# A change to a kernel

A Trainium2 kernel in Tile. Each change is traced through the code before it is run; then its result is given, and at the end why.

## The inputs

From the reference program:

~~~python
D_MODEL = 1024
BATCH = 1
SEQ = 1024
DEPTH = 1
N_META = 16
SSD_HEAD_DIM = 64
SSD_INNER = D_MODEL
SSD_HEADS = SSD_INNER // SSD_HEAD_DIM
SSD_GROUPS = 2
SSD_STATE = 128
SSD_CONV = 4
CHUNK = 128
SB_HEAD_DIM = 64
SB_WIDTH = D_MODEL
SB_HEADS = SB_WIDTH // SB_HEAD_DIM
Q_BLOCK = 128
MIX_WIDTH = SSD_INNER + SB_WIDTH
D_FF = 256 * ((8 * D_MODEL // 3 + 255) // 256)
FFN_CONV = 3
EPS = 1e-6
XBC_WIDTH = SSD_INNER + 2 * SSD_GROUPS * SSD_STATE
OFF_Z = 0
OFF_XBC = OFF_Z + SSD_INNER
OFF_DT = OFF_XBC + XBC_WIDTH
OFF_Q = OFF_DT + SSD_HEADS
OFF_K = OFF_Q + SB_WIDTH
OFF_V = OFF_K + SB_WIDTH
IN_COLS = OFF_V + SB_WIDTH
D_MIX = D_MODEL
NORM_EPS = 1e-6
GLA_HEADS = 4
GLA_DK = 64
GLA_DV = 128
GLA_KW = GLA_HEADS * GLA_DK
GLA_VW = GLA_HEADS * GLA_DV
GLA_GATE_RANK = 16
GLA_TAU = 16.0
GLA_CHUNK = 64
RWKV_HEAD = 64
RWKV_W = D_MIX - GLA_VW
RWKV_HEADS = RWKV_W // RWKV_HEAD
RWKV_DECAY_RANK = 64
RWKV_A_RANK = 64
RWKV_GN_EPS = 64e-5
GLA_IN = sum(GLA_SPLITS)
def setup_inputs(seed=0):
    out = dict(first_inputs(seed))
    for name, value in second_inputs(seed + 1).items():
        if name != "x":
            out[name + "_2"] = value
    return out
def setup_inputs(seed=0):
    import zlib
    import numpy as np
    out = dict(_drawn_inputs(seed))
    spreads = {}
    factors = {'ssd_conv_b': 5.757,
     'ffn_conv_b': 8.0,
     'gla_gate_bias_2': 5.15,
     'gla_norm_w_2': 4.399,
     'rwkv_w_up_2': 5.16,
     'rwkv_a0_2': 6.796,
     'rwkv_k_k_2': 15.944,
     'rwkv_k_a_2': 3.761,
     'rwkv_ln_w_2': 4.801,
     'rwkv_ln_b_2': 22.3}
    for name, (base, spread) in spreads.items():
        noise = np.random.default_rng([zlib.crc32(name.encode()), seed]).standard_normal(out[name].shape)
        drawn = base * np.exp(spread * noise) if base else spread * noise
        out[name] = __import__('jax').numpy.asarray(drawn.astype(out[name].dtype))
    for name, factor in factors.items():
        out[name] = (out[name] * factor).astype(out[name].dtype)
    return out
~~~

## The kernel

This version passes the check below. Parts that the changes do not touch are left out, as marked.

~~~python
from contextlib import ExitStack
import numpy as np
import concourse.bass as bass
import concourse.tile as tile
from concourse import mybir
F32 = mybir.dt.float32
F32R = mybir.dt.float32r
AF = mybir.ActivationFunctionType
ALU = mybir.AluOpType
PSUM = bass.MemoryType.PSUM
D = 1024
SEQ = 1024
META = 16
L = META + SEQ
SKIP = 14
NY = L - SKIP
KD = 8
NT = 9
TW = 114
T0 = 128
GW = 342
# ... lines 22 to 24 left out
TOFF = [0] + [T0 + TW * i for i in range(NT - 1)]
TLEN = [T0] + [TW] * (NT - 1)
PIECES = [(0, 356), (356, 342), (698, 342)]
PN = [(0, 342), (342, 342), (684, 342)]
PQ = [(0, 340), (340, 342), (682, 342)]
BLOCKS = {356: 4, 342: 3, 340: 4}
# ... lines 31 to 38 stand in the diff
def _vec(name, n):
    global NVEC
    VECS[name] = (NVEC, n)
    NVEC += n
for _n, _c in (
    ("mix_pre_g", 8), ("ssd_norm_g", 8), ("sb_norm_g", 8), ("mix_post_g", 8),
# ... lines 45 to 49 left out
    ("ln_w", 4), ("ln_b", 4), ("gla_b", 2), ("gla_g", 1),
# ... lines 51 to 70 left out
class K:
    def __init__(self, ctx, tc, io, dump=None, stop=None):
        self.ctx, self.tc, self.nc, self.io = ctx, tc, tc.nc, io
        self.dump = dump or (lambda *a: None)
# ... lines 75 to 79 left out
    def t(self, pool, shape, tag, dt=F32, bufs=None):
        kw = {} if bufs is None else {"bufs": bufs}
        return pool.tile(list(shape), dt, tag=tag, name=self.nm(tag), **kw)
    def ps(self, tag):
        g = "mm" if tag == "mm" else "x"
        return self.pp.tile([128, 512], F32, tag=g, name=self.nm(tag), bufs=2 if g == "mm" else 6)
    def vec(self, name, i):
        return self.V[:, VECS[name][0] + i : VECS[name][0] + i + 1]
    def setup(self):
        ctx, tc, nc = self.ctx, self.tc, self.nc
        self.cp = ctx.enter_context(tc.tile_pool(name="cp", bufs=1))
        self.wp = ctx.enter_context(tc.tile_pool(name="wp", bufs=2))
# ... lines 92 to 97 left out
        self.ident = self.t(c, [128, 128], "ident")
# ... lines 99 to 110 left out
    def split(self, hi, lo, src):
        self.nc.scalar.activation(hi, src, AF.Copy)
        self.nc.vector.tensor_tensor(lo, src, hi.bitcast(F32), ALU.subtract)
    def weight(self, src, m=128, kd=KD, pool=None, tag="whi", tag2="wlo", bufs=2):
        nc = self.nc
        pool = pool or self.wp
        raw = self.t(self.wp, [128, kd, m], "wraw", bufs=WRAW)
        nc.sync.dma_start(out=raw, in_=src[:, :kd, :])
        hi = self.t(pool, [128, kd, m], tag, F32R, bufs=bufs)
        lo = self.t(pool, [128, kd, m], tag2, F32R, bufs=bufs)
        self.split(hi, lo, raw)
        return hi, lo
# ... lines 123 to 125 left out
    def mm3_g(self, out, w, xh, xl, cols):
        nc = self.nc
        wh, wl = w
# ... lines 129 to 135 left out
    def piece_g(self, w, i, evac, m=128, skip=0, tag="mm"):
        hi, lo = self.a[i]
        n = hi.shape[2] - (0 if i else skip)
        ps = self.ps(tag)
# ... lines 140 to 142 left out
        for _ in self.piece_g(*a, **k):
            pass
    def project_g(self, w, evac, m=128, skip=0, fine=False):
        for i in range(3):
            g = self.piece_g(w, i, evac, m, skip)
            if fine:
                yield from g
            else:
                for _ in g:
                    pass
            yield
    @staticmethod
    def robin(*gens):
        live = list(gens)
# ... lines 157 to 165 left out
    def weave(main, fill, rate):
        due = 0.0
        for _ in main:
# ... lines 169 to 172 left out
        for _ in fill:
            pass
    def rinv_c(self, pool, accs, nt, w, width, tag="ri_s"):
        nc = self.nc
        ps = self.ps("tr")
        for i in range(nt):
            for j, acc in enumerate(accs):
                nc.tensor.matmul(
                    ps[:w, i : i + 1], acc[:, i * w : (i + 1) * w], self.ones[:, 0:1],
                    start=j == 0, stop=j == len(accs) - 1,
                )
        s = self.t(pool, [128, 16], tag)
        v = self.t(self.cp, [128, 16], "ri_v")
        a = self.t(self.cp, [128, 16], "ri_a")
        v, s, a = (x[:w, :nt] for x in (v, s, a))
        nc.vector.tensor_scalar(v, ps[:w, :nt], 1.0 / width, EPS, ALU.mult, ALU.add)
        self.rsqrt(s, v, a)
        return s
    def rinv_b(self, pool, s):
        nc = self.nc
        w, nt = s.shape
        R = self.t(pool, [128, nt * w], "ri_R")
        per = 512 // w
        for j in range(0, nt, per):
            n = min(per, nt - j)
            pr = self.ps("tr")
            for i in range(n):
                nc.tensor.matmul(
                    pr[:, i * w : (i + 1) * w], s[:, j + i : j + i + 1].to_broadcast([w, 128]),
                    self.ident[:w, :w], start=True, stop=True,
                )
            nc.scalar.activation(R[:, j * w : (j + n) * w], pr[:, : n * w], AF.Copy)
        return R
    def rinv(self, pool, accs, nt, w, width):
        return self.rinv_b(pool, self.rinv_c(self.cp, accs, nt, w, width))
    def sumsq(self, pool, acc, src, first, eng=None):
# ... lines 209 to 211 left out
        else:
            sq = self.t(pool, list(acc.shape), "sq", bufs=1)
# ... lines 214 to 217 left out
    def normalise(self, pool, i, k, src, g, R):
        nc = self.nc
        hi, lo = self.a[i]
# ... lines 221 to 223 left out
    def norm_in(self, p):
        nc = self.nc
        slots = [("yg", 2), ("yg", 2), ("sz", 2), ("sz", 2), ("xdt", 1), ("xds", 1), ("prev", 1)]
        for i, (o, n) in enumerate(PIECES):
# ... lines 228 to 236 left out
            R = self.rinv(p, accs, nb, n // nb, D)
# ... lines 238 to 241 left out
    def ssd(self):
        nc, tc = self.nc, self.tc
        with ExitStack() as st:
            p1 = st.enter_context(tc.tile_pool(name="s1", bufs=1))
            p = st.enter_context(tc.tile_pool(name="s2", bufs=1))
            ident = self.ident
# ... lines 248 to 259 left out
            def conv_tile(j, out):
# ... lines 261 to 263 left out
                def ev(i, ps):
# ... lines 265 to 273 left out
            def bc(g, Bf, C):
# ... lines 275 to 278 left out
                for cs in ((0,), (1, 2, 3, 4), (5, 6, 7, 8)):
                    pt = self.ps("tr")
                    pc = self.ps("sc")
                    n = TLEN[cs[0]]
                    lo = SKIP if cs[0] == 0 else 0
# ... lines 284 to 306 left out
            pt = self.ps("tr")
# ... lines 308 to 319 left out
            pa = self.ps("tr")
            pe = self.ps("tr")
# ... lines 322 to 337 left out
                ph = self.ps("tr")
# ... lines 339 to 368 left out
            def process(hp):
# ... lines 370 to 373 left out
                for cs in ((0,), (1, 2, 3, 4), (5, 6, 7, 8)):
                    pt = self.ps("tr")
# ... lines 376 to 390 left out
                    pst = self.ps("tr")
# ... lines 392 to 408 left out
                        pb = self.ps("sc")
# ... lines 410 to 446 left out
    def attention(self):
        nc, tc = self.nc, self.tc
        with ExitStack() as st:
            p1 = st.enter_context(tc.tile_pool(name="t1", bufs=1))
            p = st.enter_context(tc.tile_pool(name="t2", bufs=1))
            ident = self.ident
# ... lines 453 to 456 left out
            def proj(hp):
                s2 = {}
                qkv[hp] = s2
                for a, nmx in enumerate("qk"):
                    w = self.weight(self.io["w_in"][W1_QKV + 3 * hp + a])
                    hi = self.t(p, [128, L], nmx + "h", F32R)
                    lo = self.t(p, [128, L], nmx + "l", F32R, bufs=2 if nmx == "k" else 1)
                    def ev(i, ps):
                        o, n = PIECES[i]
                        self.split(hi[:, o : o + n], lo[:, o : o + n], ps)
                    yield from self.project_g(w, ev, fine=True)
                    second = lo if nmx == "q" else hi
                    for b in range(2):
                        s = self.t(p, [128, L], f"s{nmx}{b}", F32R, bufs=2)
                        for half, src in ((b, hi), (1 - b, second)):
                            nc.sync.dma_start(
                                out=s[64 * half : 64 * half + 64, :].bitcast(F32), in_=src[64 * b : 64 * b + 64, :].bitcast(F32)
                            )
                        s2[nmx, b] = s
                s2["kl"] = lo
                w = self.weight(self.io["w_in"][W1_QKV + 3 * hp + 2])
                vf = self.t(p, [128, L], "vf")
                s2["v"] = vf
                def evv(i, ps):
                    o, n = PIECES[i]
                    nc.scalar.activation(vf[:, o : o + n], ps, AF.Copy)
                yield from self.project_g(w, evv, fine=True)
            units = [(b, g, q) for g in range(3) for q in range(g, -1, -1) for b in range(2)]
            held, pvs, carry, os, v2s = {}, {}, {}, {}, {}
            def values(hp):
                vf = qkv[hp]["v"]
                v2 = v2s[0] = self.t(p, [128, NT, 2, 128], "v2", F32R)
                for cs in ((0,), (1, 2, 3, 4), (5, 6, 7, 8)):
                    pt = self.ps("tr")
# ... lines 491 to 510 left out
                ps = self.ps("sc")
# ... lines 512 to 532 left out
            def turn(hp, u, k):
# ... lines 534 to 537 left out
                pt = self.ps("tr")
# ... lines 539 to 541 left out
                wh = self.t(p, [128, GW], "wh", F32R, bufs=WB)
                wl = self.t(p, [128, GW], "wl", F32R, bufs=WB)
                cs = slice(TW * i0, GW)
                self.split(wh[:n, cs], wl[:n, cs], pt[:n, cs])
                return wh, wl, n, j, cs
            def value(hp, u, k, w):
                b, g, q = u
                wh, wl, n, j, cs = w
# ... lines 550 to 563 left out
                if b == 1:
                    cs = slice(GW * g, GW * g + GW)
# ... lines 566 to 599 left out
            def norm_piece(i, src, r, g, rest=1):
                R = self.rinv_b(p, r)
# ... lines 602 to 608 left out
            def y_ssd():
                for i in range(3):
                    yield from norm_piece(i, self.d_yg, self.r_ssd[:, 3 * i : 3 * i + 3], "ssd_norm_g", Y_REST)
                def out(m):
                    w = self.weight(self.io["w_out"][0, m])
                    def ev(i, ps):
# ... lines 615 to 641 left out
            with tc.manual_schedule(engines={mybir.EngineType.PE}):
                due = 0.0
# ... lines 644 to 650 left out
    def load_act(self, pool, src, n, tag="ld", bufs=2):
        x = self.t(pool, [128, n], tag, bufs=bufs)
        self.nc.sync.dma_start(out=x, in_=src)
        return x
    def residual(self, pool, i, x, gname, R, res, dst, skip, gnext):
# ... lines 656 to 667 left out
        R = self.rinv(pool, accs, nb, n // nb, D)
# ... lines 669 to 673 left out
    def mix(self):
        nc, tc = self.nc, self.tc
        with tc.tile_pool(name="m1", bufs=1) as p, tc.tile_pool(name="m2", bufs=1) as p2:
# ... lines 677 to 701 left out
    def ffn(self):
        nc, tc = self.nc, self.tc
        p2 = [(512 * i, 512) for i in range(2)]
        with ExitStack() as st:
# ... lines 706 to 740 left out
            for ci, ch in enumerate(chunks):
# ... lines 742 to 748 left out
                def down(i, m, w, acc=None):
                    o, n = PQ[i]
                    wh, wl = w
# ... lines 752 to 768 left out
                def last(i):
                    n = PQ[i][1]
                    accs = [self.t(p, [128, n], f"pacc{j}") for j in range(2)]
                    for m in range(8):
                        if i == 0:
                            w = self.t(p_, [128, 2, nk, 128], slots[m][0], F32R, bufs=slots[m][1])
                            raw = self.t(self.wp, [128, nk, 128], "wraw", bufs=WRAW)
# ... lines 776 to 784 left out
                for i, (o, n) in enumerate(PQ):
# ... lines 786 to 788 left out
                    rest = self.residual(
                        p, i, f[i], "ffn_post_g", self.R, lambda m, s=slice(o, o + n): self.d_h1[m][:, s],
                        lambda m, s=slice(o, o + n): self.d_h2[m][:, s], 0, "norm_w_2",
                    )
                for _ in rest:
                    pass
    def layer2(self):
        nc, tc = self.nc, self.tc
        ident = self.ident
        with ExitStack() as st:
            pc = st.enter_context(tc.tile_pool(name="l2c", bufs=1))
            wua = self.t(pc, [128, 512], "wua")
            nc.sync.dma_start(out=wua, in_=self.io["w_ua"])
            gup = self.t(pc, [16, 256], "gup")
            nc.sync.dma_start(out=gup, in_=self.io["gate_up"])
            omu = self.t(pc, [128, 13], "omu")
            mu0 = VECS["mu"][0]
            nc.vector.tensor_scalar(omu, self.V[:, mu0 : mu0 + 13], -1.0, 1.0, ALU.mult, ALU.add)
            rst = self.t(pc, [128, 8, 64], "rst")
            nc.gpsimd.memset(rst, 1.0)
            nc.gpsimd.memset(rst[:, :, 0:1], 0.0)
# ... lines 810 to 814 left out
            nc.gpsimd.tensor_copy(id2[0:64, :], ident[0:64, 0:64])
            nc.gpsimd.tensor_copy(id2[64:128, :], ident[64:128, 64:128])
            msk = self.t(pc, [128, 128], "msk")
            for r in range(2):
                rows = slice(64 * r, 64 * r + 64)
                nc.gpsimd.tensor_copy(msk[rows, 0:64], self.tri[rows, 64 * r : 64 * r + 64])
                nc.gpsimd.tensor_tensor(msk[rows, 64:128], msk[rows, 0:64], id2[rows, :], ALU.subtract)
            xt0 = self.t(pc, [128, 8, 32], "xt0")
            nc.sync.dma_start(out=xt0, in_=self.io["xt0"])
            self.l2 = dict(xt0=xt0, wua=wua, gup=gup, omu=omu, rst=rst, bo=bo, id2=id2, msk=msk)
# ... lines 825 to 859 stand in the diff
                try:
                    next(g)
                except StopIteration:
                    return
            yield
    @staticmethod
    def multi(main, *sides):
        due = [0.0] * len(sides)
        for _ in main:
            for i, (g, rate) in enumerate(sides):
                due[i] += rate
                while due[i] >= 1.0:
                    due[i] -= 1.0
                    next(g, None)
    def need(self, *tiles):
        while not self.ready.issuperset(tiles):
            next(self.fill)
    def fills(self):
        nc = self.nc
        p = self.l2p
        d_u = self.d_u
        omu = self.l2["omu"]
        def raw(ti, fn=AF.Copy, m=128):
            dst = self.d_glr if ti is None else d_u[ti]
            w = self.weight(self.io["w_glr"] if ti is None else self.io["w_in2"][ti], m)
            def ev(i, ps):
                o, n = PQ[i]
# ... lines 887 to 893 stand in the diff
            last = [self.t(p, [128, 1], f"last{i}", bufs=2) for i in range(2)]
            mu = self.vec("mu", mi)
            def ev(i, ps):
                o, n = PQ[i]
                t = self.t(p, [128, GW], "fillt", bufs=1)
                nc.scalar.activation(t[:, :n], ps, AF.Copy, scale=omu[:, mi : mi + 1])
                x = self.t(p, [128, GW], "fill", bufs=2)
                nc.vector.scalar_tensor_tensor(x[:, 1:n], ps[:, 0 : n - 1], mu, t[:, 1:n], ALU.mult, ALU.add)
                if i < 2:
                    nc.vector.tensor_copy(last[i], ps[:, n - 1 : n])
                if i == 0:
                    nc.gpsimd.tensor_copy(x[:, 0:1], t[:, 0:1])
                else:
                    nc.vector.scalar_tensor_tensor(x[:, 0:1], last[i - 1], mu, t[:, 0:1], ALU.mult, ALU.add)
# ... lines 908 to 914 stand in the diff
            for ti in (17 + pr, 19 + pr, 21 + 2 * pr, 22 + 2 * pr):
                yield from raw(ti)
            for b in range(2):
                yield from raw(25 + 2 * pr + b, AF.Silu)
        yield from mixed(0, 12)
        for pr in range(4):
# ... lines 921 to 972 stand in the diff
            yield
        R = self.rinv(p, accs, 4, 128, D)
        yield
        for m in range(8):
            d = xs[m // 4][:, m % 4, :]
            nc.vector.scalar_tensor_tensor(d, d, self.vec("final_norm_w_2", m), R, ALU.mult, ALU.mult)
            nc.sync.dma_start(out=self.io["out"][m][:, s], in_=d)
            yield
    def rw_prep(self, p, job, J):
        nc = self.nc
        pr, hf = job
        L2 = self.l2
        ident, rst, bo, id2, msk, wua = self.ident, L2["rst"], L2["bo"], L2["id2"], L2["msk"], L2["wua"]
        NU, NCH, HT = 16, 8, 512
        T = lambda shape, tag, bufs=1: self.t(p, shape, tag, bufs=bufs)
        o = HT * hf
        hs = slice(o, o + HT)
        c3 = lambda x: x.rearrange("p (c t) -> p c t", t=64)
        self.need(0, 1 + 3 * pr, 2 + 3 * pr, 3 + 3 * pr)
        wa = T([128, HT], "wa")
        nc.sync.dma_start(out=wa, in_=self.d_u[0][:, hs])
        k0 = T([128, HT], "k0", RWB)
        r0 = T([128, HT], "r0", RWB)
        PRV = T([128, NCH, 192], "PRV")
        v3 = PRV[:, :, 128:192]
        nc.sync.dma_start(out=k0, in_=self.d_u[1 + 3 * pr][:, hs])
        nc.sync.dma_start(out=r0, in_=self.d_u[2 + 3 * pr][:, hs])
        nc.sync.dma_start(out=v3, in_=c3(self.d_u[3 + 3 * pr][:, hs]))
        lw = T([128, HT], "lw")
        a = T([128, HT], "a")
        for j, (dst, bias) in enumerate(((lw, "w0"), (a, "a0"))):
            ps = self.ps("sc")
            rows = slice(64 * j, 64 * j + 64)
# ... lines 1006 to 1010 left out
        D65 = T([128, NCH, 65], "D65")
        nc.gpsimd.memset(D65[:, :, 0:1], 1.0)
        nc.scalar.activation(D65[:, :, 1:65], c3(lw), AF.Exp)
        Di = T([128, NCH, 64], "Di")
        nc.scalar.activation(Di, c3(lw), AF.Exp, scale=-1.0)
        DC = T([128, NCH, 1], "DC", 2)
        nc.gpsimd.tensor_copy(DC, D65[:, :, 64:65])
        yield
        QC = T([128, NCH, 128], "QC")
        sq = T([128, HT], "mxt", 1)
        nc.scalar.activation(sq, k0, AF.Square, scale=self.vec("k_k", pr))
        pn = self.ps("tr")
        for i in range(4):
            nc.tensor.matmul(pn[:, 2 * i : 2 * i + 2], sq[:, 128 * i : 128 * i + 128], bo[:, 0:128:64], start=True, stop=True)
# ... lines 1025 to 1028 left out
        pk = self.ps("tr")
        for i in range(4):
            for b in range(2):
                nc.tensor.matmul(
                    pk[64 * b : 64 * b + 64, 128 * i : 128 * i + 128],
                    ss[:, 2 * i + b : 2 * i + b + 1].to_broadcast([128, 64]), ident, start=True, stop=True,
                )
        kk = T([128, HT], "lw")
        nc.vector.scalar_tensor_tensor(kk, k0, self.vec("k_k", pr), pk, ALU.mult, ALU.mult)
        t = T([128, HT], "mxt", 1)
        nc.vector.tensor_scalar(t, a, 1.0, self.vec("k_a", pr), ALU.subtract, ALU.mult)
        nc.vector.scalar_tensor_tensor(k0, t, 1.0, k0, ALU.add, ALU.mult)
        nc.vector.tensor_tensor(PRV[:, :, 64:128], c3(kk), D65[:, :, 0:64], ALU.mult)
        nc.vector.tensor_tensor(PRV[:, :, 0:64], c3(r0), D65[:, :, 1:65], ALU.mult)
        yield
# ... lines 1044 to 1050 stand in the diff
        for q in range(0, NU, 4):
            ps = self.ps("sc")
            for i in range(4):
                b, c = divmod(q + i, 8)
                rows = slice(64 * b, 64 * b + 64)
                nc.tensor.matmul(ps[:, 128 * i : 128 * i + 128], QC[rows, c, :], PRV[rows, c, 0:128], start=True, stop=True)
            p3 = ps.rearrange("p (u t) -> p u t", u=4)
            nc.vector.tensor_tensor(AB[:, q : q + 4, :], p3[:, :, 64:128], msk[:, None, 64:128].to_broadcast([128, 4, 64]), ALU.mult)
            nc.vector.tensor_tensor(SB[:, q : q + 4, 64:128], p3[:, :, 0:64], msk[:, None, 0:64].to_broadcast([128, 4, 64]), ALU.mult)
            yield
        dA = self.t(self.dr, [2, 32, NU, 32], "dA", bufs=2)
        XA = T([128, 32, 32], "XA", 2)
        for k in range(2):
            rows = slice(32 * k, 32 * k + 32)
            nc.sync.dma_start(out=dA[k], in_=AB[rows, :, 32 * k : 32 * k + 32])
            for g in range(4):
                nc.sync.dma_start(out=XA[64 * k + 16 * g : 64 * k + 16 * g + 16], in_=dA[k].rearrange("i u t -> u i t"))
        hat = QC
        nc.gpsimd.tensor_tensor(hat, QC, DC.to_broadcast([128, NCH, 128]), ALU.mult)
        RG = T([128, NCH, 128], "RG", 2)
        nc.gpsimd.tensor_tensor(
            RG[:, :, 0:64], id2[:, None, :].to_broadcast([128, NCH, 64]), DC.to_broadcast([128, NCH, 64]), ALU.mult
        )
        nc.gpsimd.tensor_copy(RG[:, :, 64:128], PRV[:, :, 0:64])
        nc.vector.scalar_tensor_tensor(r0, r0, self.vec("r_k", pr), k0, ALU.mult, ALU.mult)
        pbn = self.ps("sc")
        nc.tensor.matmul(pbn, bo, r0, start=True, stop=True)
        bv = T([128, NCH, 64], "bv", 2)
        nc.vector.tensor_tensor(bv, v3, c3(pbn), ALU.mult)
        yield
        for q in range(0, NU, 8):
            pa = self.ps("tr")
            pb = self.ps("tr")
# ... lines 1084 to 1091 left out
        for q in range(0, NU, 8):
            ps = self.ps("sc")
            for i in range(8):
                nc.tensor.matmul(ps[0:64, 64 * i : 64 * i + 64], AB[64:128, q + i, :], PBV[64:128, q + i, 0:64], start=True, stop=True)
            nc.scalar.activation(PBV[0:64, q : q + 8, 64:128], ps[0:64].rearrange("p (u t) -> p u t", u=8), AF.Copy)
            yield
        J.update(SB=SB, AB=AB, PBV=PBV, XA=XA, RG=RG, bv=bv)
    def rw_solve(self, p, J):
        nc = self.nc
        L2 = self.l2
        NU = 16
        T = lambda shape, tag, bufs=1: self.t(p, shape, tag, bufs=bufs)
        AB, XA = J["AB"], J["XA"]
        XT = T([128, 8, 32], "XT")
        nc.gpsimd.tensor_copy(XT, L2["xt0"])
        for i in range(31):
            n = i // 4 + 1
            sh = [128, n, 31 - i]
            xm = T([128, 8 * 31], "XM", 1)
            m_ = xm[:, : n * (31 - i)].rearrange("p (j t) -> p j t", j=n)
            nc.vector.tensor_tensor(
                m_, XA[:, i : i + 1, i + 1 :].to_broadcast(sh), XT[:, :n, i : i + 1].to_broadcast(sh), ALU.mult
            )
            d = XT[:, :n, i + 1 :]
            nc.vector.tensor_tensor(d, d, m_, ALU.subtract)
            if i % 3 == 2:
                yield
        dT = self.t(self.dr, [2, 32, NU, 32], "dT", bufs=2)
        TT = T([64, NU, 64], "TT")
        TZ = XA[0:64, 0:NU, :]
        nc.gpsimd.memset(TT[32:64, :, 0:32], 0.0)
        for k in range(2):
# ... lines 1124 to 1130 stand in the diff
        for i in range(NU):
            nc.tensor.matmul(ps[32:64, 32 * i : 32 * i + 32], AB[0:32, i, 32:64], TZ[0:32, i, :], start=True, stop=True)
        nc.scalar.activation(TZ[32:64], ps[32:64].rearrange("p (u t) -> p u t", t=32), AF.Copy)
        yield
        ps = self.ps("sc")
        for i in range(NU):
            nc.tensor.matmul(ps[0:32, 32 * i : 32 * i + 32], TZ[32:64, i, :], TT[32:64, i, 32:64], start=True, stop=True)
        nc.scalar.activation(TT[0:32, :, 32:64], ps[0:32].rearrange("p (u t) -> p u t", t=32), AF.Copy, scale=-1.0)
        yield
        J["TT"] = TT
    def rw_chain(self, p, job, J):
        nc = self.nc
        pr, hf = job
        ident = self.ident
        NU, NCH, HT = 16, 8, 512
        T = lambda shape, tag, bufs=1: self.t(p, shape, tag, bufs=bufs)
        hs = slice(HT * hf, HT * hf + HT)
        SB, AB, PBV, TT, RG, bv = (J[n] for n in ("SB", "AB", "PBV", "TT", "RG", "bv"))
        if hf == 0:
# ... lines 1150 to 1153 left out
        self.need(13 + pr)
        sg = T([128, HT], "sg")
        nc.sync.dma_start(out=sg, in_=self.d_u[13 + pr][:, hs])
        W = AB[0:64]
        for q in range(0, NU, 8):
            ps = self.ps("sc")
# ... lines 1160 to 1165 left out
            for z in range(2):
                p3 = ps[64 * z : 64 * z + 64].rearrange("p (u t) -> p u t", u=4)
                us_ = slice(q + 4 * z, q + 4 * z + 4)
                nc.scalar.activation(W[:, us_, :], p3[:, :, 0:64], AF.Copy)
                nc.vector.tensor_scalar(PBV[0:64, us_, 0:64], p3[:, :, 64:128], -1.0, None, ALU.mult)
            yield
        for q in range(0, NCH, 4):
            ps = self.ps("sc")
# ... lines 1174 to 1178 left out
            nc.vector.tensor_tensor(RG[:, q : q + 4, :], RG[:, q : q + 4, :], p3, ALU.subtract)
            yield
        Y = T([128, 4, 128], "Y")
        for c in range(NCH):
            Mn = T([128, 64], "M", 2)
            for b in range(2):
                ps = self.ps("sc")
                rows = slice(64 * b, 64 * b + 64)
                u_ = 8 * b + c
                nc.tensor.matmul(ps[:, 0:64], SB[:, u_, :], PBV[:, u_, 0:64], start=True, stop=False)
                nc.tensor.matmul(ps[:, 0:64], RG[rows, c, :], M[rows, :], start=False, stop=True)
# ... lines 1190 to 1196 stand in the diff
        nc.vector.tensor_reduce(mean, Y2, axis=mybir.AxisListType.X, op=ALU.add)
        nc.vector.tensor_scalar(mean, mean, 1.0 / 64, None, ALU.mult)
        nc.vector.tensor_tensor(Y2, Y2, mean[:, :, None].to_broadcast([128, 8, 64]), ALU.subtract)
        ysq = T([128, 8, 64], "yf")
        nc.scalar.activation(ysq, Y2, AF.Square)
        yield
        nc.vector.tensor_reduce(vv, ysq, axis=mybir.AxisListType.X, op=ALU.add)
        nc.vector.tensor_scalar(vv, vv, 1.0 / 64, 64e-5, ALU.mult, ALU.add)
        self.rsqrt(ss, vv, aa)
        nc.vector.tensor_tensor(Y2, Y2, ss[:, :, None].to_broadcast([128, 8, 64]), ALU.mult)
        yield
        pt = self.ps("tr")
        for i in range(4):
            nc.tensor.transpose(pt[:, 128 * i : 128 * i + 128], Y[:, i, :], ident)
        yf = T([128, HT], "yf")
        nc.scalar.activation(yf, pt, AF.Identity, scale=self.vec("ln_w", pr), bias=self.vec("ln_b", pr))
        nc.vector.tensor_tensor(yf, yf, bv.rearrange("p c t -> p (c t)"), ALU.add)
        nc.vector.tensor_tensor(yf, yf, sg, ALU.mult)
        nc.sync.dma_start(out=self.d_m[4 + pr][:, hs], in_=yf)
        self.dump(f"rw{pr}_{hf}", yf)
        yield
    def rsqrt(self, s, v, a):
        nc = self.nc
        nc.scalar.activation(s, v, AF.Sqrt)
        nc.vector.reciprocal(s, s)
        nc.vector.tensor_tensor(a, s, s, ALU.mult)
# ... lines 1223 to 1291 stand in the diff
                    c = 4 * h + i
# ... lines 1293 to 1339 stand in the diff
        e = self.t(pool, shape, "sp_e")
        u = self.t(pool, shape, "sp_u")
        nc.scalar.activation(e, x, AF.Abs)
        nc.scalar.activation(e, e, AF.Exp, scale=-1.0)
        nc.vector.tensor_scalar(u, e, 1.0, None, ALU.add)
        nc.vector.scalar_tensor_tensor(e, u, 1.0, e, ALU.subtract, ALU.subtract)
        nc.scalar.activation(u, u, AF.Ln)
        nc.vector.tensor_tensor(u, u, e, ALU.subtract)
        nc.vector.scalar_tensor_tensor(out, x, 0.0, u, ALU.max, ALU.add)
    def run(self):
# ... lines 1350 to 1353 left out
        self.d_h1 = self.t(self.dr, [8, 128, SEQ], "d_h1")
        self.d_m = self.t(self.dr, [8, 128, SEQ], "d_m")
        self.d_u = self.t(self.dr, [29, 128, SEQ], "d_u")
        self.d_x = self.t(self.dr, [8, 128, SEQ], "d_x")
        self.d_glr = self.t(self.dr, [16, SEQ], "d_glr")
        self.d_h2 = self.t(self.dr, [8, 128, SEQ], "d_h2")
# ... lines 1360 to 1365 left out
def tiles_of(w, cols):
    k = w.shape[0] // 128
# ... lines 1368 to 1386 left out
    a["w_out2"] = tiles_of(i["w_out_2"][0], range(0, D, 128))
# ... lines 1388 to 1412 left out
def build(arrays, make_dump=None, stop=None):
    import concourse.bacc as bacc
    nc = bacc.Bacc("TRN2", target_bir_lowering=False, num_devices=1)
    io = {n: nc.dram_tensor("in_" + n, list(v.shape), F32, kind="ExternalInput").ap() for n, v in arrays.items()}
    io["out"] = nc.dram_tensor("out_0", [KD, 128, SEQ], F32, kind="ExternalOutput").ap()
# ... lines 1418 to 1428 left out
~~~

## The check

Each version is built for the chip and then run in the instruction-level simulator with its race detector on. The run must end, and the outputs must be finite and agree with the reference within bounds. A version can fail by a data race, a semaphore race, a deadlock, NaN or inf, wrong values, a read of memory that it has not written, or a refusal by the build. The simulator fills memory that was never written with NaN and refuses most reads of bytes that still belong to an earlier tile. Tile gives a tile its slot at its first write; tiles of one tag take their slots in the order in which the code first writes them, while other ready work may be reordered; a deadlock over slots is found when the kernel is built.

## Change 1, to the kernel above

~~~diff
--- before.py
+++ after.py
@@ -31,8 +31,7 @@
 C_XBC, C_DT, C_Q, C_K, C_V = 1024, 2560, 2576, 3600, 4624
 VECS = {}
 NVEC = 0
-GLA_RATE, RW_RATE, FILL_RATE = 0.15, 0.9, 0.2
-RW_RATE2 = 0.4
+G0_RATE, G1_RATE, G2_RATE, R_RATE, R5_RATE, S_WAIT = 3.0, 2.0, 2.0, 1.4, 1.2, 8
 WRAW, WB, KPB, BTB = 2, 3, 9, 9
 RWB = 1
 A_RATE, Y_RATE, A_LAG, A_LAG2, A6_RATE, Y_REST = 0.667, 1.5, 4, 3, 1.2, 2
@@ -825,35 +824,56 @@
             self.l2p = pc
             self.ready, self.M, self.done = set(), None, 0
             self.fill = fill = self.fills()
-            with tc.tile_pool(name="gl", bufs=1) as p:
-                for pr in range(2):
-                    self.multi(self.gla(p, pr), (fill, GLA_RATE))
-            with tc.tile_pool(name="rw", bufs=1) as p:
-                jobs = [(pr, hf) for pr in range(4) for hf in range(2)]
-                J = [{} for _ in jobs]
-                prep = [self.rw_prep(p, j, x) for j, x in zip(jobs, J)]
-                solve = [self.rw_solve(p, x) for x in J]
-                chain = [self.rw_chain(p, j, x) for j, x in zip(jobs, J)]
-                self.multi(prep[0], (fill, 0.5))
-                for n in range(9):
-                    side = prep[n + 1] if n < 7 else iter(())
-                    if n == 8:
-                        for _ in fill:
-                            pass
-                        self.finish_w(p)
-                        side = self.finish(p, 0)
-                    self.multi(
-                        chain[n - 1] if n else solve[0], (solve[n] if 0 < n < 8 else iter(()), RW_RATE2),
-                        (side, RW_RATE), (fill, FILL_RATE),
-                    )
-                    if n < 8:
-                        for _ in solve[n]:
-                            pass
-                    self.done = n
-                    for _ in side:
+            with tc.manual_schedule(engines={mybir.EngineType.PE}):
+                with tc.tile_pool(name="gl", bufs=1) as p:
+                    G = [{}, {}]
+                    gate = [self.gla_gate(p, pr, G[pr]) for pr in range(2)]
+                    main = [self.gla_main(p, pr, G[pr]) for pr in range(2)]
+                    self.need(None, 17, 19)
+                    self.merge([(gate[0], 1)], G0_RATE)
+                    self.merge([(main[0], 60), (gate[1], 12)], G1_RATE)
+                    self.merge([(main[1], 60)], G2_RATE)
+                with tc.tile_pool(name="rw", bufs=1) as p:
+                    jobs = [(pr, hf) for pr in range(4) for hf in range(2)]
+                    J = [{} for _ in jobs]
+                    prep = [self.rw_prep(p, j, x) for j, x in zip(jobs, J)] + [iter(())] * 2
+                    solve = [self.rw_solve(p, x) for x in J] + [iter(())]
+                    chain = [iter(())] + [self.rw_chain(p, j, x) for j, x in zip(jobs, J)]
+                    self.merge([(prep[0], 1)], 1.0)
+                    for n in range(9):
+                        side = self.until(prep[n + 1])
+                        if n == 8:
+                            for _ in fill:
+                                pass
+                            self.finish_w(p)
+                            side = self.finish(p, 0)
+                        rate = R_RATE if n < 5 else R5_RATE
+                        self.merge([(self.until(chain[n]), 12), (solve[n], 24), (side, 8)], rate)
+                        self.merge([(chain[n], 8), (prep[n + 1], 12)], rate)
+                        self.done = n
+                    for _ in self.finish(p, 1):
                         pass
-                for _ in self.finish(p, 1):
-                    pass
+    def merge(self, gens, rate):
+        live = [[0.0, i, g, 1.0 / n] for i, (g, n) in enumerate(gens)]
+        due = 0.0
+        while live:
+            x = min(live)
+            try:
+                next(x[2])
+            except StopIteration:
+                live.remove(x)
+                continue
+            x[0] += x[3]
+            due += rate
+            while due >= 1.0:
+                due -= 1.0
+                next(self.fill, None)
+    @staticmethod
+    def until(g):
+        for x in g:
+            if x:
+                return
+            yield
     def low(self, g, off):
         while True:
             with self.tc.high_priority(offset=-off):
@@ -887,7 +907,7 @@
                 x = self.t(p, [128, GW], "fill", bufs=2)
                 nc.scalar.activation(x[:m, :n], ps, fn)
                 nc.sync.dma_start(out=dst[:, o : o + n], in_=x[:m, :n])
-            yield from self.project_g(w, ev, m)
+            yield from self.project_g(w, ev, m, fine=True)
             self.ready.add(ti)
         def mixed(ti, mi, final=None):
             w = self.weight(self.io["w_in2"][ti])
@@ -908,7 +928,7 @@
                 if ti == 0:
                     nc.scalar.activation(x[0:64, :n], x[0:64, :n], AF.Tanh)
                 nc.sync.dma_start(out=d_u[ti][:, o : o + n], in_=x[:, :n])
-            yield from self.project_g(w, ev)
+            yield from self.project_g(w, ev, fine=True)
             self.ready.add(ti)
         yield from raw(None, m=16)
         for pr in range(2):
@@ -921,52 +941,58 @@
             for j, mi in ((0, 4 + pr), (1, pr), (2, 8 + pr)):
                 yield from mixed(1 + 3 * pr + j, mi)
             yield from raw(13 + pr, AF.Silu)
-        while self.done < 6:
+        while self.done < 4:
             yield
         for i, (o, n) in enumerate(PQ):
             hi, lo = self.act(i, n)
-            for k in range(7):
+            for k in range(6):
                 x = self.t(p, [128, GW], "fill", bufs=2)
                 nc.sync.dma_start(out=x[:, :n], in_=self.d_m[k][:, o : o + n])
                 self.split(hi[:, k, :], lo[:, k, :], x[:, :n])
                 if k % 2:
                     yield
         for m in range(8):
-            w = self.weight(self.io["w_out2"][m], kd=7)
+            w = self.weight(self.io["w_out2"][m], kd=6)
             def ev(i, ps):
                 o, n = PQ[i]
                 x = self.t(p, [128, GW], "fill", bufs=2)
                 nc.sync.dma_start(out=x[:, :n], in_=self.d_h2[m][:, o : o + n])
                 nc.vector.tensor_tensor(x[:, :n], ps, x[:, :n], ALU.add)
                 nc.sync.dma_start(out=self.d_x[m][:, o : o + n], in_=x[:, :n])
-            yield from self.project_g(w, ev)
+            yield from self.project_g(w, ev, fine=True)
     def finish_w(self, p):
         nc = self.nc
-        raw = self.t(p, [128, 8, 128], "PRV")
-        for m in range(8):
-            nc.sync.dma_start(out=raw[:, m, :], in_=self.io["w_out2"][m][:, 7, :])
-        wh = self.t(p, [128, 8, 128], "QC", F32R)
-        wl = self.t(p, [128, 8, 128], "XA", F32R, bufs=2)
-        self.split(wh, wl, raw)
-        self.w7 = wh, wl
+        self.w7 = []
+        for k, tags in enumerate((("PRV", "QC"), ("XA", "XA"))):
+            raw = self.t(self.wp, [128, 8, 128], "wraw", bufs=WRAW)
+            for m in range(8):
+                nc.sync.dma_start(out=raw[:, m, :], in_=self.io["w_out2"][m][:, 6 + k, :])
+            w = [self.t(p, [128, 8, 128], t, F32R, bufs=2 if t == "XA" else 1) for t in tags]
+            self.split(w[0], w[1], raw)
+            self.w7.append(w)
     def finish(self, p, hf):
         nc = self.nc
         s = slice(512 * hf, 512 * hf + 512)
-        wh, wl = self.w7
         xs = [self.t(p, [128, 4, 512], t, bufs=2) for t in ("SB", "PBV")]
         accs = [self.t(p, [128, 512], t, bufs=1) for t in ("a", "Di")]
         for m in range(8):
             nc.sync.dma_start(out=xs[m // 4][:, m % 4, :], in_=self.d_x[m][:, s])
-        x = self.t(p, [128, 512], "k0", bufs=RWB)
-        nc.sync.dma_start(out=x, in_=self.d_m[7][:, s])
-        hi = self.t(p, [128, 512], "r0", F32R, bufs=RWB)
-        lo = self.t(p, [128, 512], "lw", F32R)
-        self.split(hi, lo, x)
+        h = []
+        for k, (t0, t1, t2) in enumerate((("k0", "r0", "lw"), ("k0", "wa", "D65"))):
+            x = self.t(p, [128, 512], t0, bufs=RWB)
+            nc.sync.dma_start(out=x, in_=self.d_m[6 + k][:, s])
+            hi = self.t(p, [128, 512], t1, F32R, bufs=RWB)
+            lo = self.t(p, [128, 512], t2, F32R)
+            self.split(hi, lo, x)
+            h.append((hi, lo))
+            yield
         for m in range(8):
             ps = self.ps("sc")
-            nc.tensor.matmul(ps, wh[:, m, :], hi, start=True, stop=False)
-            nc.tensor.matmul(ps, wh[:, m, :], lo, start=False, stop=False)
-            nc.tensor.matmul(ps, wl[:, m, :], hi, start=False, stop=True)
+            for k in range(2):
+                (wh, wl), (hi, lo) = self.w7[k], h[k]
+                nc.tensor.matmul(ps, wh[:, m, :], hi, start=k == 0, stop=False)
+                nc.tensor.matmul(ps, wh[:, m, :], lo, start=False, stop=False)
+                nc.tensor.matmul(ps, wl[:, m, :], hi, start=False, stop=k == 1)
             d = xs[m // 4][:, m % 4, :]
             nc.vector.tensor_tensor(d, ps, d, ALU.add)
             self.sumsq2(p, accs, d, m)
@@ -1044,7 +1070,7 @@
         nc.vector.tensor_tensor(kk, kk, a, ALU.mult)
         nc.vector.tensor_tensor(QC[:, :, 0:64], c3(kk), Di, ALU.mult)
         nc.vector.tensor_tensor(QC[:, :, 64:128], c3(k0), Di, ALU.mult)
-        yield
+        yield 1
         SB = T([128, NU, 128], "SB", 2)
         AB = T([128, NU, 64], "AB", 2)
         PBV = T([128, NU, 128], "PBV", 2)
@@ -1124,7 +1150,8 @@
             rows = slice(32 * k, 32 * k + 32)
             nc.sync.dma_start(out=dT[k].rearrange("(j g) u t -> (g u) j t", g=4), in_=XT[64 * k : 64 * k + 64])
             nc.sync.dma_start(out=TT[rows, :, rows], in_=dT[k])
-        yield
+        for _ in range(S_WAIT):
+            yield
         for i in range(NU):
             nc.vector.transpose(TZ[0:32, i, :], TT[0:32, i, 0:32])
         ps = self.ps("sc")
@@ -1190,7 +1217,7 @@
                 nc.vector.tensor_copy(Mn[rows, :], ps[0:64, 0:64])
                 nc.scalar.activation(Y[64 * (c % 2) : 64 * (c % 2) + 64, c // 2, rows], ps[64:128, 0:64], AF.Copy)
             M = Mn
-            yield
+            yield c == NCH - 1
         self.M = M
         Y2 = Y.rearrange("p c (h d) -> p (c h) d", d=64)
         mean, vv, ss, aa = (T([128, 8], f"gn{i}") for i in range(4))
@@ -1223,69 +1250,75 @@
         nc.vector.tensor_tensor(a, a, v, ALU.mult)
         nc.vector.tensor_scalar(a, a, -0.5, 1.5, ALU.mult, ALU.add)
         nc.vector.tensor_tensor(s, s, a, ALU.mult)
-    def gla(self, p, pr):
+    def gla_load(self, p, ti, tag, bufs=2):
+        self.need(ti)
+        x = self.t(p, [128, SEQ], tag, bufs=bufs)
+        self.nc.sync.dma_start(out=x, in_=self.d_u[ti])
+        return x
+    def gla_gate(self, p, pr, G):
         nc = self.nc
         L2 = self.l2
-        ident, rst, gup = self.ident, L2["rst"], L2["gup"]
+        rst, gup = L2["rst"], L2["gup"]
         T = lambda shape, tag, bufs=1: self.t(p, shape, tag, bufs=bufs)
         self.need(None, 17 + pr, 19 + pr)
         glr = T([16, SEQ], "glr")
         nc.sync.dma_start(out=glr, in_=self.d_glr)
-        def proj(ti, tag, bufs=2):
-            self.need(ti)
-            return self.load_act(p, self.d_u[ti], SEQ, tag, bufs)
-        q = proj(17 + pr, "q")
-        k = proj(19 + pr, "k")
-        x = T([128, SEQ], "gx")
+        q = self.gla_load(p, 17 + pr, "q")
+        k = self.gla_load(p, 19 + pr, "k", 1)
+        x = T([128, SEQ], "gx", 2)
+        yield
         for i in range(2):
             ps = self.ps("sc")
             s = slice(512 * i, 512 * i + 512)
             nc.tensor.matmul(ps, gup[:, 128 * pr : 128 * pr + 128], glr[:, s], start=True, stop=True)
             nc.scalar.activation(x[:, s], ps, AF.Identity, bias=self.vec("gla_b", pr))
-        yield
-        e = T([128, SEQ], "ge")
+            yield
+        e = T([128, SEQ], "ge", 2)
         u = T([128, SEQ], "gu")
-        nc.scalar.activation(e, x, AF.Abs)
-        nc.scalar.activation(e, e, AF.Exp, scale=-1.0)
-        nc.vector.tensor_scalar(u, e, 1.0, None, ALU.add)
-        nc.vector.scalar_tensor_tensor(e, u, 1.0, e, ALU.subtract, ALU.subtract)
-        nc.scalar.activation(u, u, AF.Ln)
-        nc.vector.tensor_tensor(u, u, e, ALU.subtract)
-        yield
-        nc.vector.scalar_tensor_tensor(x, x, 0.0, u, ALU.min, ALU.subtract)
-        nc.vector.tensor_scalar(x, x, 1.0 / 16, None, ALU.mult)
+        eb = T([128, 16, 64], "eb", 2)
         for i in range(2):
             s = slice(512 * i, 512 * i + 512)
-            nc.vector.tensor_tensor_scan(u[:, s], rst.rearrange("p c t -> p (c t)"), x[:, s], 0.0, ALU.mult, ALU.add)
+            e_, u_, x_ = e[:, s], u[:, s], x[:, s]
+            nc.scalar.activation(e_, x_, AF.Abs)
+            nc.scalar.activation(e_, e_, AF.Exp, scale=-1.0)
+            nc.vector.tensor_scalar(u_, e_, 1.0, None, ALU.add)
+            nc.vector.scalar_tensor_tensor(e_, u_, 1.0, e_, ALU.subtract, ALU.subtract)
+            nc.scalar.activation(u_, u_, AF.Ln)
+            yield
+            nc.vector.tensor_tensor(u_, u_, e_, ALU.subtract)
+            nc.vector.scalar_tensor_tensor(x_, x_, 0.0, u_, ALU.min, ALU.subtract)
+            nc.vector.tensor_scalar(x_, x_, 1.0 / 16, None, ALU.mult)
+            nc.vector.tensor_tensor_scan(u_, rst.rearrange("p c t -> p (c t)"), x_, 0.0, ALU.mult, ALU.add)
             yield
         u3 = u.rearrange("p (c t) -> p c t", t=64)
-        eb = T([128, 16, 64], "eb")
-        nc.scalar.activation(eb, u3, AF.Exp)
-        e3 = e.rearrange("p (c t) -> p c t", t=64)
         x3 = x.rearrange("p (c t) -> p c t", t=64)
-        k3 = k.rearrange("p (c t) -> p c t", t=64)
         q3 = q.rearrange("p (c t) -> p c t", t=64)
-        nc.vector.scalar_tensor_tensor(q3, q3, 0.125, eb, ALU.mult, ALU.mult)
-        nc.scalar.activation(e, u, AF.Exp, scale=-1.0)
-        nc.vector.tensor_tensor(x3, u3[:, :, 63:64].to_broadcast([128, 16, 64]), u3, ALU.subtract)
-        nc.scalar.activation(x, x, AF.Exp)
-        yield
-        nc.vector.tensor_tensor(e, e, k, ALU.mult)
-        nc.vector.tensor_tensor(x, x, k, ALU.mult)
-        ki, ks = e, x
-        yield
+        for i in range(2):
+            s = slice(512 * i, 512 * i + 512)
+            c = slice(8 * i, 8 * i + 8)
+            nc.vector.tensor_tensor(x3[:, c], u3[:, c, 63:64].to_broadcast([128, 8, 64]), u3[:, c], ALU.subtract)
+            nc.scalar.activation(x[:, s], x[:, s], AF.Exp)
+            nc.vector.tensor_tensor(x[:, s], x[:, s], k[:, s], ALU.mult)
+            yield
+            nc.scalar.activation(eb[:, c], u3[:, c], AF.Exp)
+            nc.scalar.activation(e[:, s], u[:, s], AF.Exp, scale=-1.0)
+            yield
+            nc.vector.scalar_tensor_tensor(q3[:, c], q3[:, c], 0.125, eb[:, c], ALU.mult, ALU.mult)
+            nc.gpsimd.tensor_tensor(e[:, s], e[:, s], k[:, s], ALU.mult)
+            yield
+        G.update(q=q, ki=e, ks=x, eb=eb)
+    def gla_main(self, p, pr, G):
+        nc = self.nc
+        L2 = self.l2
+        ident = self.ident
+        T = lambda shape, tag, bufs=1: self.t(p, shape, tag, bufs=bufs)
+        q, ki, ks, eb = (G[n] for n in ("q", "ki", "ks", "eb"))
         kst = T([128, 16, 64], "kst")
         Vt = T([128, 16, 128], "vt")
         for b in range(2):
             hrow = slice(64 * b, 64 * b + 64)
-            for h in range(2):
-                pt = self.ps("tr")
-                for i in range(8):
-                    c = 8 * h + i
-                    nc.tensor.transpose(pt[0:64, 64 * i : 64 * i + 64], ks[hrow, 64 * c : 64 * c + 64], ident[hrow, hrow])
-                nc.scalar.activation(kst[hrow, 8 * h : 8 * h + 8, :], pt[0:64].rearrange("p (c t) -> p c t", c=8), AF.Copy)
-                yield
-            v = proj(21 + 2 * pr + b, "v")
+            v = self.gla_load(p, 21 + 2 * pr + b, "v")
+            yield
             for h in range(4):
                 pt = self.ps("tr")
                 for i in range(4):
@@ -1293,47 +1326,69 @@
                     nc.tensor.transpose(pt[0:64, 128 * i : 128 * i + 128], v[:, 64 * c : 64 * c + 64], ident)
                 nc.scalar.activation(Vt[hrow, 4 * h : 4 * h + 4, :], pt[0:64].rearrange("p (c t) -> p c t", c=4), AF.Copy)
                 yield
+        for h in range(2):
+            for b in range(2):
+                hrow = slice(64 * b, 64 * b + 64)
+                pt = self.ps("tr")
+                for i in range(8):
+                    c = 8 * h + i
+                    nc.tensor.transpose(pt[0:64, 64 * i : 64 * i + 64], ks[hrow, 64 * c : 64 * c + 64], ident[hrow, hrow])
+                nc.scalar.activation(kst[hrow, 8 * h : 8 * h + 8, :], pt[0:64].rearrange("p (c t) -> p c t", c=8), AF.Copy)
+                yield
         S = T([128, 16, 128], "S")
         nc.gpsimd.memset(S[:, 0, :], 0.0)
         for c in range(15):
             for b in range(2):
                 hrow = slice(64 * b, 64 * b + 64)
-                ps = self.ps("tr" if b else "sc")
+                ps = self.ps("tr")
                 nc.tensor.matmul(ps[hrow, 0:128], kst[hrow, c, :], Vt[hrow, c, :], start=True, stop=True)
                 nc.vector.scalar_tensor_tensor(
                     S[hrow, c + 1, :], S[hrow, c, :], eb[hrow, c, 63:64], ps[hrow, 0:128], ALU.mult, ALU.add
                 )
             yield
         ST = T([128, 16, 64], "ST")
-        for b in range(2):
-            hrow = slice(64 * b, 64 * b + 64)
-            o = T([128, SEQ], "go", 2)
-            for h in range(2):
-                ps = self.ps("sc")
-                for i in range(8):
-                    cs = slice(64 * (8 * h + i), 64 * (8 * h + i) + 64)
-                    nc.tensor.matmul(ps[hrow, 64 * i : 64 * i + 64], ki[hrow, cs], q[hrow, cs], start=True, stop=True)
+        o = [T([128, SEQ], "go", 2) for b in range(2)]
+        for h in range(2):
+            pss = [self.ps("sc") for b in range(2)]
+            for i in range(8):
+                cs = slice(64 * (8 * h + i), 64 * (8 * h + i) + 64)
+                for b in range(2):
+                    hrow = slice(64 * b, 64 * b + 64)
+                    nc.tensor.matmul(pss[b][hrow, 64 * i : 64 * i + 64], ki[hrow, cs], q[hrow, cs], start=True, stop=True)
+            for b in range(2):
+                hrow = slice(64 * b, 64 * b + 64)
                 nc.vector.tensor_tensor(
-                    ST[hrow, 8 * h : 8 * h + 8, :], ps[hrow].rearrange("p (c t) -> p c t", t=64),
+                    ST[hrow, 8 * h : 8 * h + 8, :], pss[b][hrow].rearrange("p (c t) -> p c t", t=64),
                     L2["msk"][hrow, None, 0:64].to_broadcast([64, 8, 64]), ALU.mult,
                 )
+            yield
+        for h in range(2):
+            for b in range(2):
+                hrow = slice(64 * b, 64 * b + 64)
                 po = self.ps("pv")
                 for i in range(8):
                     c = 8 * h + i
                     d = po[:, 64 * i : 64 * i + 64]
                     nc.tensor.matmul(d, Vt[hrow, c, :], ST[hrow, c, :], start=True, stop=False)
                     nc.tensor.matmul(d, S[hrow, c, :], q[hrow, 64 * c : 64 * c + 64], start=False, stop=True)
-                nc.scalar.activation(o[:, 512 * h : 512 * h + 512], po, AF.Copy)
+                    if i % 4 == 3:
+                        yield
+                nc.scalar.activation(o[b][:, 512 * h : 512 * h + 512], po, AF.Copy)
+        for b in range(2):
+            sq = T([128, SEQ], "gsq")
+            nc.scalar.activation(sq, o[b], AF.Square)
+            for _ in range(3):
                 yield
-            sq = T([128, SEQ], "gsq")
-            nc.scalar.activation(sq, o, AF.Square)
-            R = self.rinv(p, [sq], 8, 128, 128)
-            yield
-            g = proj(25 + 2 * pr + b, "gg")
-            nc.vector.scalar_tensor_tensor(o, o, self.vec("gla_g", 0), R, ALU.mult, ALU.mult)
-            nc.vector.tensor_tensor(o, o, g, ALU.mult)
-            nc.sync.dma_start(out=self.d_m[2 * pr + b], in_=o)
-            self.dump(f"gla{2*pr+b}", o)
+            r = self.rinv_c(self.cp, [sq], 8, 128, 128)
+            for _ in range(3):
+                yield
+            R = self.rinv_b(p, r)
+            yield
+            g = self.gla_load(p, 25 + 2 * pr + b, "gg", 1)
+            nc.vector.scalar_tensor_tensor(o[b], o[b], self.vec("gla_g", 0), R, ALU.mult, ALU.mult)
+            nc.vector.tensor_tensor(o[b], o[b], g, ALU.mult)
+            nc.sync.dma_start(out=self.d_m[2 * pr + b], in_=o[b])
+            self.dump(f"gla{2*pr+b}", o[b])
             yield
     def softplus(self, pool, out, x, shape):
         nc = self.nc
~~~

### Trace

1. Hunks in order.
- Rates: `GLA_RATE, RW_RATE, FILL_RATE` and `RW_RATE2` go; `G0_RATE` to `S_WAIT` arrive.
- `layer2`: the job loops move under `tc.manual_schedule` for PE; `merge` and `until` are new.
- `raw` and `mixed`: `fine=True`, so yields occur while a "mm" bank is held.
- Tail of `fills`: gate `done < 4`, k range 6, `kd=6`, `fine=True`.
- `finish_w`, `finish`: two k rows; tags wraw, PRV, QC, XA twice; k0, r0, lw, wa, D65.
- `rw_prep`: `yield 1`. `rw_solve`: `S_WAIT` yields. `rw_chain`: `yield c == NCH - 1`.
- `gla` becomes `gla_load`, `gla_gate`, `gla_main`; tags k and gg drop to 1 buffer, gx, ge and eb rise to 2.

2. Are any removed names still read? The printed uses of the old rates all lay in the removed `layer2` lines. `multi` and `low` stay as methods. `self.gla` was called only in the removed loop.

3. `merge`: `x = min(live)` compares lists; a tie on the float falls to the index i, which is unique, so generators are never compared. `live.remove(x)` finds the same list. `next(self.fill, None)` tolerates exhaustion, and it runs outside the job generators, while `need` runs inside them; the fill generator is therefore never re-entered.

4. `until(g)` leaves its for loop at a truthy yield. Does that close g? `chain` and `prep` keep references, so g resumes later. List lengths: prep 8+2=10, largest index 9 at n=8; solve 8+1, index 8; chain 1+8, index 8. All are in range.

5. Order of J at stage n: chain[n] is job n-1, solve[n] is job n, prep[n+1] is job n+1. n=0: prep[0] ran to its end, so `J.update` is done; solve[0] runs, prep[1] stops at `yield 1`, and the second merge finishes it. n=4: chain[4] reads J[3]["TT"], written by solve[3] in stage 3. n=8: chain[8] is job 7, the others empty. Each key exists before it is read. `self.M = M` runs on the resume after c=7, in the second merge, before chain[n+1] begins.

6. Can three jobs contend for SB, AB, PBV and RG, each with two buffers? prep[n+1] allocates SB, AB and PBV after `yield 1`, hence in the second merge. Chain[n] stopped at c=7, after the last printed reads of job n-1's SB, PBV and RG; AB's use as `W` is earlier. Two live jobs remain, n and n+1. XA likewise: solve[n] ended in the first merge.

7. bv is read at the chain's end, after `until`, so it is the sharper case. Second merge steps: chain at 0, .125, .25; prep at 0, .083, .167, .25, .333. The chain's third step at .25 holds the transposes and `bv.rearrange`. Prep's four AB steps fall at 0 to .25, and bv is written in the fifth, at .333. The read of job n-1's bv is emitted before the write of job n+1's. Even a late order would hold only one PSUM tile, `pbn`, of six.

8. TT has one buffer. Solve[n] first writes it in its 11th step, at 10/24=.417; chain[n] has then taken steps at 0, .083 and so on, past the q loop over `NU`. Lines 1160 to 1165, which would show the TT reads, are left out; the chain's printed remainder names TT nowhere. XT, XM, Y, sg, yf serve one generator at a time. `S_WAIT` only delays the PE work behind the dT DMAs, whose ordering Tile still supplies.

9. PE order is now the written order. A cycle would need a slot whose last reader is emitted after the next claimant, with that reader, or work that it depends on, held behind the claimant. "mm" has 2 banks and fill holds one piece at a time. Group "x" has 6: `gla_main` holds one `po` across yields, or two `pss` without a yield; gate[1] holds one, evacuated before its yield. That is three at most. The printed rw generators evacuate before they yield. No cycle forms.

10. GLA buffers. Main[0] reads q, ge (ki), gx (ks), eb of pr=0 while gate[1] writes pr=1: two buffers each. k, gu, glr have one and are read only by the gate; gate[0] has finished. gg has one and is used in sequence. ri_s in cp: `rinv_c`, three yields, then `rinv_b`; gate[1] has no rsqrt, and the printed fill has none either. `need(17+pr)` tiles come before any `done` wait in fill.

11. GLA arithmetic. x is overwritten by last minus u only after its scan ran; e is overwritten by exp(-u) after `u_ - e_`. `rst` is 512 wide and resets every 64, so halves scan separately with initial 0, as before. `x3[:, c]` is [128,8,64] and the broadcast matches. k times exp(last-u), k times exp(-u) and 0.125 q exp(u) are unchanged. The new Pool multiply has all operands in SBUF, so the Trainium skill's ban on GpSimd touching PSUM is respected.

12. PSUM in GLA: pss[0] and pss[1] are separate tiles, so matmuls of row tiles 0 and 64 write different banks. The Trainium skill's PSUM page makes different row tiles in one bank a hazard; each `po`, `pt` and `ps` serves one b. In `po`, each 64-column group is opened and closed before the next start, so clearing the bank's bits harms no open group; a yield after i=3 falls between groups.

13. Space: gl loses k and gg (8 KiB) and gains gx, ge, eb (12 KiB), giving about 96 KiB: 13×4 + glr 4 + kst 4 + vt 8 + S 8 + ST 4 + go 8 + gsq 4 + ri_R 4. The rw pool, opened after gl closes, already needs about 100 KiB from its printed tags, so the peak does not move. In finish, D65 has 520 elements for 512; PRV 1536 and XA 1024 for 1024.

14. Fill's tail: rows d_m[0..3] come from GLA, d_m[4], d_m[5] from pr=0,1, that is chain[1..4]. `self.done = 4` is set after chain[4] is exhausted, so the six reads follow the writes. Weights take `kd=6`, columns 0..5; `finish_w` takes 6 and 7. Together that is eight, with none missing or doubled. The loop bound in `mm3_g` is left out.

15. finish: hf=0 reads d_m[6][:, :512] (job 4, chain[5]) and d_m[7][:, :512] (job 6, chain[7]), all emitted by n=7. d_x is complete because fill is drained first. xs takes job 6's SB and PBV slots while chain[8] reads job 7's; finish(1) comes after chain[8]. k0 is reused for k=1 after its split; r0, lw, wa, D65 are distinct, so h keeps both pairs. w7 holds PRV, QC and two XA slots, and no later XA claimant exists. Start is at k=0's first matmul, stop at k=1's last: six matmuls in one group.

16. Weighing: no fault followed from the printed lines. The riskiest access is the SB/AB/PBV allocation of job n+1 beside chain[n]; `yield c == NCH - 1` with `until` closes it. Residual doubt lies in the PE order around left-out lines and in pools closing under the manual schedule. The forecast is a pass.

Verdict before the run: it passes the check (chance of passing: 83 in 100).

### Result

The version passed the check.

## Why change 1 passed

A near version produced NaN or inf:

~~~text
NonfiniteError: d_m_9_84 has 21760 nan elements, 49.707602339181285%
~~~

From that version to this one:

~~~diff
--- before.py
+++ after.py
@@ -850,6 +850,6 @@
                         rate = R_RATE if n < 5 else R5_RATE
                         self.merge([(self.until(chain[n]), 12), (solve[n], 24), (side, 8)], rate)
+                        self.merge([(chain[n], 8), (prep[n + 1], 12)], rate)
                         self.done = n
-                        self.merge([(chain[n], 8), (prep[n + 1], 12)], rate)
                     for _ in self.finish(p, 1):
                         pass
~~~

The easiest place to break is the hand-over of `d_m[5]` through DRAM. The tail of `fills` passes `while self.done < 4:` and copies `d_m[k]` for `range(6)`. Row 5 comes from jobs 2 and 3. Job 3's `nc.sync.dma_start(out=self.d_m[4 + pr][:, hs], in_=yf)` writes columns 512 to 1023 in `chain[4]`, after the stop at `yield c == NCH - 1`, so only in stage 4's second merge. With `self.done = n` below that merge, `chain[4]` is exhausted before the gate opens.

The near version sets it above. Each merge step then pulls `fill` at 1.4 while the write waits for the chain's third resumed step, behind five other steps, which make six pulls (in floating point 5 × 1.4 falls just short of 7). If `fill` is already parked at the gate, the sixth pull reads row 5 of piece (340, 342).

The message fits: 128 × 342 = 43776 elements, 21760 of them NaN, or 170 columns, exactly 512 to 681.

The rule, from the code: a plain Python flag opens the gate, so it must be set after the producer's write is emitted. A read traced before its write has nothing earlier to wait for. The message names the tile `d_m` and not the row; that the row is 5 follows from the count, since no other row read there still lacks columns 512 to 1023.

The trace in hindsight. Step 14 decided it: "`self.done = 4` is set after chain[4] is exhausted, so the six reads follow the writes." That is the very order the near version reverses.

Step 16 nevertheless ranked the SB/AB/PBV allocation as riskiest; the near run shows the `done` flag to be the break that was met.

The pass settles, for the simulator, the PE order argued in step 9 and doubted in step 16, and the closing of pools under the manual schedule. Step 8 rested partly on the left-out TT reads, step 14 on the unseen bound in `mm3_g`, and steps 1 and 9 on the left-out body of `piece_g`. Timing on the chip: not run.

To carry over. When interleaved generators hand data over through DRAM behind a Python flag, and a producer's last part moves into a later merge, check that the flag is set only after the step that emits the final write, since the consumer is advanced inside that same merge.
